# A change to a kernel

A Trainium2 kernel in raw Bass. Each change is traced through the code before it is run; then its result is given, and at the end why.

## The inputs

From the reference program:

~~~python
D_MODEL = 1024
BATCH = 1
SEQ = 512
DEPTH = 2
MLA_HEADS = 8
QK_NOPE_DIM = 64
QK_ROPE_DIM = 32
V_HEAD_DIM = 64
Q_LORA_RANK = 384
KV_LORA_RANK = 256
ROPE_THETA = 10000.0
Q_BLOCK = 128
MLA_WIDTH = MLA_HEADS * V_HEAD_DIM
POOL_WINDOWS = (2, 4, 8, 16)
POOL_GROUP_DIM = 64
POOL_WIDTH = len(POOL_WINDOWS) * POOL_GROUP_DIM
SG_HEADS = 4
SG_HEAD_DIM = 64
SG_WIDTH = SG_HEADS * SG_HEAD_DIM
SG_CHUNK = 128
D_MIX = MLA_WIDTH + POOL_WIDTH + SG_WIDTH
IN_COLS = Q_LORA_RANK + KV_LORA_RANK + QK_ROPE_DIM + POOL_WIDTH + 2 * SG_WIDTH
D_FF = -(-(8 * D_MODEL) // (3 * 256)) * 256
EPS = 1e-6
GRID_W = 64
CTX_LEN = 256
N_EVEN = (DEPTH + 1) // 2
N_ODD = DEPTH // 2
H_A = 4
DK_A = 128
DV_A = 128
H_B = 4
DK_B = 64
DV_B = 128
CONV_W = 3
CHUNK = 32
MIX_W = H_A * DV_A + H_B * DV_B
N_HEADS_C = 8
N_KV_C = 2
GROUP_C = N_HEADS_C // N_KV_C
HEAD_DIM = 128
AXIS_DIM = HEAD_DIM // 2
D_QKV_C = (N_HEADS_C + 2 * N_KV_C) * HEAD_DIM
D_FF_2 = ((8 * D_MODEL // 3 + 255) // 256) * 256
def setup_inputs(seed=0):
    out = dict(first_inputs(seed))
    for name, value in second_inputs(seed + 1).items():
        if name != "x":
            out[name + "_2"] = value
    return out
def setup_inputs(seed=0):
    import zlib
    import numpy as np
    out = dict(_drawn_inputs(seed))
    spreads = {}
    factors = {'q_norm': 8.0,
     'kv_norm': 6.834,
     'norm_g_2': 2.742,
     'hgrn_lb_2': 4.798,
     'ab_out_g_2': 8.0,
     'attn_qk_g_2': 8.0}
    for name, (base, spread) in spreads.items():
        noise = np.random.default_rng([zlib.crc32(name.encode()), seed]).standard_normal(out[name].shape)
        drawn = base * np.exp(spread * noise) if base else spread * noise
        out[name] = __import__('jax').numpy.asarray(drawn.astype(out[name].dtype))
    for name, factor in factors.items():
        out[name] = (out[name] * factor).astype(out[name].dtype)
    return out
~~~

## The kernel

This version passes the check below. Parts that the changes do not touch are left out, as marked.

~~~python
from contextlib import ExitStack, contextmanager
import numpy as np
import concourse.bass as bass
from concourse import mybir
F32 = mybir.dt.float32
F32R = mybir.dt.float32r
I32 = mybir.dt.int32
ALU = mybir.AluOpType
ACT = mybir.ActivationFunctionType
AX = mybir.AxisListType
P = 128
T = 512
TC = 256
D = 1024
KD = D // P
# ... lines 16 to 18 left out
NH, NOPE, VD = 8, 64, 64
# ... lines 20 to 29 left out
HA = 4
DKB = 64
class Tally:
    def __init__(self, known):
        self.known, self.n, self.marks, self.bodies, self.loop = known, {}, {}, {}, {}
    def did(self, engine, *names):
        self.n[engine] = self.n.get(engine, 0) + 1
        self.also(engine, *names)
        return 1
    def also(self, engine, *names):
        where = self.loop.get(engine)
        for name in names:
            self.marks[engine, name] = (self.n[engine], where[0] if where else None)
    def at(self, engine, name, i=None):
        marks, bodies = self.known
        if not marks:
            return 1
        n, loop = marks[engine, name]
        if loop is None:
            return n
        body, times = bodies[engine, loop]
        return n + (times - 1 if i is None else i) * body
# ... lines 52 to 66 left out
    def turns(self, engine, handle, name, times, done=0):
# ... lines 68 to 93 left out
    axis, half = 64, 32
# ... lines 95 to 125 left out
    at, parts = {}, []
    for name, a in cols.items():
        a = np.ascontiguousarray(a, np.float32)
        at[name] = (sum(x.shape[1] for x in parts), a.shape[1])
        parts.append(a)
    return np.concatenate(parts, axis=1), at
def build(nc, a, out, scratch, known):
    tally = Tally(known)
    did, at, now = tally.did, tally.at, tally.now
    ctx = ExitStack()
    with ctx:
# ... lines 137 to 148 left out
        def lay(start, *wanted):
            made = []
            for name, shape, dtype in wanted:
                made.append(place(name, shape, dtype, start))
                start += (size(shape) + 31) // 32 * 32
            return (*made, start)
        xT = keep("xT", [P, KD, T])
        hH, hL = keep("hH", [P, KD, T], F32R), keep("hL", [P, KD, T], F32R)
# ... lines 157 to 159 left out
        sq = keep("sq", [P, 2, T])
        ht = keep("ht", [P, 2, T])
        rstd = keep("rstd", [P, T])
        ncol, eps = keep("ncol", [P, 40]), keep("eps", [P, 1])
        ident, ones = keep("ident", [P, P]), keep("ones", [P, P])
# ... lines 165 to 174 left out
        conv, g_ab, g_qk, gate_b = keep("conv", [P, 3, 4]), keep("g_ab", [P, KD]), keep("g_qk", [P, 2]), keep("gate_b", [16, 1])
# ... lines 176 to 188 left out
        vtok, _ = lay(end, ("vtok", [P, 4, NH * VD], F32))
        pm, pt0, send = lay(vend, ("pm", [P, 4, T], F32), ("pt0", [P, 4, T], F32))
        pt1, _ = lay(latents, ("pt1", [P, 4, T], F32))
        pt = (pt0, pt1)
        prow, vstage = lay(vend, ("prow", [P, 2, T + 2 * PAD], F32))
        pw, pd, vr, _ = lay(vstage, ("pw", [P, 2, T + 2 * PAD], F32), ("pd", [P, 2, T], F32), ("vr", [P, 16], F32))
        vsq, _ = lay(vstage, ("vsq", [P, 4 * SGW], F32))
        qT, kend = lay(send, ("qT", [P, NH, T], F32))
        kT, end1 = lay(kend, ("kT", [P, NH, T], F32))
        posi, posf, posn, _ = lay(send, ("posi", [P, T], I32), ("posf", [P, T], F32), ("posn", [P, T], F32))
        smx, _ = lay(end1, ("smx", [P, 4, 4], F32))
        FH, FL, silu, _ = lay(stage, ("FH", [P, QUARTERS[0], T], F32R), ("FL", [P, QUARTERS[0], T], F32R), ("silu", [P, 2, T], F32))
        w_s, w_sT, w_p, sgrow, _ = lay(stage + 76 * 1024, ("w_s", [P, 4, P], F32), ("w_sT", [P, 4, P], F32),
                                       ("w_p", [P, 2, P], F32), ("sgrow", [P, SGW], F32))
# ... lines 203 to 207 left out
        place_r, _ = lay(lasting2 - size([P, P]) - size([P, 8, P]), ("place_r", [P, 8, P], F32R))
        silu1, _ = lay(arena, ("silu1", [P, 2, T], F32))
        FH1, FL1, ctxend = lay(lasting2, ("FH1", [P, QUARTERS[0], T], F32R), ("FL1", [P, QUARTERS[0], T], F32R))
        cH, cL, ctxT1, _ = lay(lasting2, ("cH", [P, KD, TC], F32R), ("cL", [P, KD, TC], F32R), ("ctxT1", [P, KD, TC], F32))
        ctxin2, _ = lay(lasting2, ("ctxin2", [P, 2, D], F32))
        ctxin, _ = lay(stage + 76 * 1024, ("ctxin", [P, 2, D], F32))
# ... lines 214 to 216 left out
        class Latent:
            def __init__(self):
                N = T
                self.n, self.N, self.sc = "t", N, N // P
                f = lambda name, *shape: (f"t_{name}", [P, *shape], F32)
                fr = lambda name, *shape: (f"t_{name}", [P, *shape], F32R)
                self.qa, self.ga, self.gb, s0, s1, self.va, self.vb, self.qb, self.kb, self.bg, last = lay(
                    lasting2, f("qa", HA, N), f("ga", HA, N), f("gb", HA, N), f("s0", HA, N), f("s1", HA, N), f("va", N // P, 4 * P),
                    f("vb", N // P, HA, P + 4), f("qb", 2, N), f("kb", 2, N), f("bg", N))
                self.s = (s0, s1)
# ... lines 227 to 233 stand in the diff
                self.both = [lay(part + k * row, fr(x, N))[0] for k, x in ((0, "rb_both"), (1, "wi_both"))]
                inner = h_region + 14 * 1024
                self.states, logs = [], inner
                for z in range(2):
                    states, logs = lay(logs, f(f"states{z}", TC // CHUNK + 1, P))
# ... lines 239 to 247 stand in the diff
                assert e <= part
                self.silu = ht
                self.y2, _ = lay(adaend, f("y2", KD, N))
        class Pass:
            def __init__(self, n, N, start):
                self.n, self.N = n, N
                f = lambda name, *shape: (f"{n}_{name}", [P, *shape], F32)
                fr = lambda name, *shape: (f"{n}_{name}", [P, *shape], F32R)
                self.FH, self.FL, self.silu, e = lay(start, fr("FH", QUARTERS[0], N), fr("FL", QUARTERS[0], N), f("silu", 2, N))
                self.y2, _ = lay(adaend, f("y2", KD, N))
                assert e <= adaend
        class ContextPass:
            def __init__(self):
# ... lines 261 to 263 left out
                fr = lambda name, *shape: (f"c_{name}", [P, *shape], F32R)
# ... lines 265 to 282 left out
                self.colA, self.colW, self.ktb, self.kw, cs0, self.st0, _ = lay(
                    r, f("colA", N // P, 64), f("colW", N // P, 64), f("ktb", 2, N), f("kw", N // P, 64), f("cs0", N // P + 1, 2 * P), f("st0", N))
                self.cs, self.st = (cs0, cs1), (self.st0, self.st1)
                self.FH, self.FL, self.silu, e = lay(h_region, fr("FH", QUARTERS[0], N), fr("FL", QUARTERS[0], N), f("silu", 2, N))
                assert e <= h_region + 14 * 1024
                self.y2, _ = lay(PT_.last, f("y2", KD, N))
                self.nH, self.nL, _ = lay(lowest, fr("nH", KD, N), fr("nL", KD, N))
                self.kH, self.kL, e = lay(arena + size([P, 2, TC]) + size([P, 2, 2 * P]), fr("kH", KD, N), fr("kL", KD, N))
                assert e <= lasting2
        PT_ = Latent()
        PC = ContextPass()
        gained, _ = lay(ctxend + 24 * 1024, ("gained", [P, 4, T], F32))
        ctxT, _ = lay(PT_.part, ("ctxT", [P, KD, TC], F32))
# ... lines 296 to 302 stand in the diff
            ("ptj", [P, 2, T + TC], F32), ("cos2", [P, T], F32), ("sin2", [P, T], F32), ("swap2", [P, P], F32), ("jcol", [P, 4, 8], F32))
        j_y, _ = lay(j_end, ("j_y", [P, KD, T], F32))
        PM = Pass("m", T, lasting)
        xin, _ = lay(latents, ("xin", [P, 4, D], F32))
        xtok, _ = lay(lasting + 28 * 1024, ("xtok", [P, 4, D], F32))
        gdiag, _ = lay(arena, ("gdiag", [P, KD, P], F32))
        G = [ctx.enter_context(nc.psum_tensor(f"G{i}", [P, 512], F32)) for i in range(4)]
        S = [ctx.enter_context(nc.psum_tensor(f"S{i}", [P, 512], F32)) for i in range(2)]
        M = [ctx.enter_context(nc.psum_tensor(f"M{i}", [P, 512], F32)) for i in range(2)]
# ... lines 312 to 321 left out
        pe_done, act_done, dve_done = sem("pe_done"), sem("act_done"), sem("dve_done")
# ... lines 323 to 387 left out
        UNITS = 4 * HA
        def unit(u):
            h, d, p = u // 4, u // 2 % 2, u % 2
            half = 1 - p if d else p
            return h, d, p, half, slice(half * TC, half * TC + TC)
# ... lines 393 to 614 left out
        def _(act):
            def here():
                return now("act")
# ... lines 618 to 635 left out
            stats_before = [None]
            def root(n, count, width, bank=M[0]):
                if n in ("t.n2", "m.n2", "m.n1"):
                    act.wait_ge(pe_done, at("pe", f"{n}.sq{KD - 1}"))
                    nc.scalar.activation(rstd[0:1, :], M[0][0:1, :], ACT.Copy).then_inc(act_done, did("act", f"{n}.row"))
                act.wait_ge(pe_done, at("pe", f"{n}.sum"))
                if root_before[0]:
                    act.wait_ge(pe_done, at("pe", root_before[0]))
                nc.scalar.activation(bank[:, 0:count], bank[:, 0:count], ACT.Sqrt, bias=eps[:, 0:1], scale=1.0 / width).then_inc(act_done, did("act", f"{n}.root"))
                root_before[0] = f"{n}.bc"
            root_before = [None]
# ... lines 647 to 692 left out
            def first_mixing(l):
# ... lines 694 to 766 left out
                def exponents(s):
# ... lines 768 to 770 left out
                    nc.scalar.activation(pm[:, s % 4, :], SCORES[s % 4][:, :], ACT.Exp, bias=smx[:, s % 4, 1:2], scale=MLA_SCALE,
                                         accum_out=smx[:, s % 4, 2:3]).then_inc(act_done, did("act", f"{n}.exp{s}"))
# ... lines 773 to 794 left out
            def context_columns(x_fresh):
# ... lines 796 to 800 left out
                def gate(d, j):
# ... lines 802 to 1085 left out
            def latent_recurrence():
# ... lines 1087 to 1095 left out
                def decays(u):
                    e1, e2 = (ht[:, i, u % 2 * TC:u % 2 * TC + TC] for i in range(2))
                    act.wait_ge(dve_done, at("dve", f"t.A{u}.x"))
                    nc.scalar.activation(e2, e1, ACT.Exp, scale=-1.0).then_inc(act_done, did("act", f"t.A{u}.e2"))
# ... lines 1100 to 1102 left out
                def keys(u):
                    act.wait_ge(pe_done, at("pe", f"t.A{u}.a"))
                    if u:
                        act.wait_ge(pe_done, at("pe", f"t.A{u - 1}.kv"))
                    nc.scalar.activation(rstd[:, 0:TC], G[2][:, 0:TC], ACT.Copy).then_inc(act_done, did("act", f"t.A{u}.kt"))
                logs(0)
                for s in range(-2, UNITS + 2):
                    if 0 <= s < UNITS:
# ... lines 1111 to 1113 left out
                    if s + 2 < UNITS:
                        decays(s + 2)
                    if s < UNITS + 1:
                        yield
                for k, bank in enumerate((M[0], M[1])):
                    act.wait_ge(pe_done, at("pe", f"t.ktb{k}"))
                    nc.scalar.activation(ps.ktb[:, k, :], bank[:, :], ACT.Copy).then_inc(act_done, did("act", f"t.ktb{k}"))
                act.wait_ge(pe_done, at("pe", f"t.A{UNITS - 1}.o"))
# ... lines 1122 to 1128 stand in the diff
                        if u == 0:
                            act.wait_ge(dve_done, at("dve", "t.colA"))
                        for q in range(2):
# ... lines 1132 to 1154 stand in the diff
                act.dma_start(ctxT[:, :, :].rearrange("p k t -> p (k t)"), scratch[1]).then_inc(ctx_back, 16)
            def ended_square(k):
                if k == 0:
                    act.wait_ge(pe_done, at("pe", stats_before[0]))
# ... lines 1159 to 1161 left out
                nc.scalar.activation(HALF_SLOTS[k], PC.y2[:, k, :], ACT.Square).then_inc(act_done, did("act", f"c.y2.sq{k}"))
            def key_values():
# ... lines 1164 to 1183 left out
                for g in range(2):
                    act.wait_ge(pe_done, at("pe", "k.k1"))
                    nc.scalar.activation(kc[:, g, :], S[0][:, g * TC:g * TC + TC], ACT.Copy).then_inc(act_done, did("act", f"k.k{g}"))
                hi(c + 3)
                for k in range(TC // P):
                    act.wait_ge(pe_done, at("pe", "k.v1"))
                    nc.scalar.activation(vc[:, k, :], S[1][:, k * 2 * P:k * 2 * P + 2 * P], ACT.Copy).then_inc(act_done, did("act", f"k.v{k}"))
                yield
                act.wait_ge(act_done, at("act", "k.k1"))
                act.wait_ge(dve_done, at("dve", f"k.n1.L{KD - 1}"))
                nc.scalar.activation(sq[:, 0, :], kc[:, :, :].rearrange("p g t -> p (g t)"), ACT.Square).then_inc(act_done, did("act", "k.nk.sq"))
# ... lines 1195 to 1197 left out
            def projected(n, y, N, K, after=()):
                c = first[f"{n}.o"]
                for k in range(K):
                    act.wait_ge(pe_done, at("pe", f"{n}.o{k}"))
                    nc.scalar.activation(y[:, k, :], G[k % 4][:, 0:N], ACT.Copy).then_inc(act_done, did("act", f"{n}.y{k}"))
# ... lines 1203 to 1249 left out
            turned = lambda g: j_qc[:, g, :] if g < NH else j_kl[:, g - NH, :]
# ... lines 1251 to 1276 left out
            for s in range(4 * NH + 4):
# ... lines 1278 to 1287 left out
                if s < 4 * NH:
# ... lines 1289 to 1291 left out
                    for b, (lo_, w, src) in enumerate(((0, TC, M[s % 2]), (TC, T, S[s % 2]))):
                        nc.scalar.activation(j_pm[:, s % 4, lo_:lo_ + w], src[:, 0:w], ACT.Exp, bias=jcol[:, s % 4, 3:4], scale=J_SCALE,
                                             accum_out=jcol[:, s % 4, 4 + b:5 + b]).then_inc(act_done, did("act", f"m.exp{s}"))
# ... lines 1295 to 1298 left out
        def _(dve):
            V = nc.vector
            def here():
                return now("dve")
# ... lines 1303 to 1324 left out
            def norming(n, K, src, gain, H, L, cols=T, shift=None, temp=ht):
                def rest(k):
                    dve.wait_ge(act_done, at("act", f"{n}.H{k}"))
                    if shift:
                        V.scalar_tensor_tensor(L[:, k, 0:cols], scaled_rows(n, temp, k, cols), shift(k), H[:, k, 0:cols].bitcast(F32), ALU.add, ALU.subtract)\
                            .then_inc(dve_done, did("dve", f"{n}.L{k}"))
                    else:
                        V.tensor_tensor(L[:, k, 0:cols], scaled_rows(n, temp, k, cols), H[:, k, 0:cols].bitcast(F32), ALU.subtract)\
                            .then_inc(dve_done, did("dve", f"{n}.L{k}"))
# ... lines 1334 to 1349 left out
            def modulation(c):
# ... lines 1351 to 1355 left out
                l, block, vs, weights, sums = piece(h // 2)
# ... lines 1357 to 1611 left out
                def own(ins, name):
                    return ins.then_inc(dve_done, did("dve", f"c.{name}"))
# ... lines 1614 to 1651 left out
            def context_recurrence():
                ps, N, nsc, nch = PC, TC, PC.sc, PC.ch
                def own(ins, name):
                    return ins.then_inc(dve_done, did("dve", f"c.{name}"))
# ... lines 1656 to 1670 left out
                def decays(z):
                    h, d = divmod(z, 2)
                    m, b = f"A{h}{d}", (ps.b0, ps.b1)[d]
                    way = slice(None, None, -1) if d else slice(None)
# ... lines 1675 to 1739 left out
                own(V.tensor_copy(lf, S[0][64:128, 0:N]), "fr")
# ... lines 1741 to 1750 left out
                for d in range(2):
                    r = slice(32 * d, 32 * d + 32)
                    way = slice(None, None, -1) if d else slice(None)
# ... lines 1754 to 1808 left out
                def out_b(z):
                    h, d = divmod(z, 2)
                    m = f"B{h}{d}"
                    dve.wait_ge(pe_done, at("pe", f"c.{m}.o"))
                    dve.wait_ge(dve_done, here())
                    own(V.tensor_scalar(low, M[0][:, N:2 * N], -1.0, None, ALU.mult), f"{m}.neg")
                    dve.wait_ge(dve_done, here())
                    own(V.tensor_tensor(low, low, S[1][:, N:2 * N], ALU.max), f"{m}.low")
                    dve.wait_ge(dve_done, here())
                    own(V.tensor_tensor(low, low, M[0][:, N:2 * N], ALU.max), f"{m}.low2")
                    dve.wait_ge(dve_done, here())
                    own(V.reciprocal(low, low), f"{m}.inv")
                    dve.wait_ge(dve_done, here())
                    if d == 0:
                        own(V.tensor_tensor(ps.ob[:, h, :], M[0][:, 0:N], low, ALU.mult), f"{m}.o")
                    else:
                        own(V.tensor_tensor(low, M[0][:, 0:N], low, ALU.mult), f"{m}.oo")
                        dve.wait_ge(dve_done, here())
                        own(V.tensor_tensor(ps.ob[:, h, :], ps.ob[:, h, :], low, ALU.add), f"{m}.o")
# ... lines 1828 to 1841 left out
                gates_of = lambda k: ps.ga[:, k, :] if k < HA else ps.gb[:, k - HA, :]
# ... lines 1843 to 1855 left out
                def rest(k):
                    dve.wait_ge(act_done, at("act", f"c.m.H{k}"))
                    own(V.tensor_tensor(hL[:, k, 0:N], ht[:, k % 2, 0:N], hH[:, k, 0:N].bitcast(F32), ALU.subtract), f"m.L{k}")
# ... lines 1859 to 1931 left out
            def own(ins, name):
                return ins.then_inc(dve_done, did("dve", f"t.{name}"))
# ... lines 1934 to 1974 left out
            def gate_rows():
# ... lines 1976 to 1980 left out
                own(V.tensor_copy(lf, S[0][64:128, :]), "fr")
# ... lines 1982 to 1986 left out
                for d in range(2):
                    r = slice(32 * d, 32 * d + 32)
                    way = slice(None, None, -1) if d else slice(None)
# ... lines 1990 to 2007 left out
            def context_feed_forward(between):
                ps, total = PC, PC.y2
                for q, count in enumerate(QUARTERS):
                    for j in range(count):
# ... lines 2012 to 2014 left out
                        up, gate = bank[:, TC:2 * TC], ps.silu[:, t % 2, :]
# ... lines 2016 to 2033 left out
            def latent_recurrence():
# ... lines 2035 to 2042 left out
                def decays(u):
                    h, d, p, half, cut = unit(u)
                    b, e1, steps, mids = ps.logs[:, h % 2, d, cut], e1_of(u), ps.steps[:, u % 4, :], ps.mids[:, d, :]
                    way = slice(None, None, -1) if d else slice(None)
# ... lines 2047 to 2073 left out
                def states_a(u):
                    h, d, p, half, _ = unit(u)
                    states = ps.states[u % 2]
                    before = ps.states[1 - u % 2][:, nch, :] if p else carryA[:, d, h, :]
# ... lines 2078 to 2127 left out
                def keys_b(u):
# ... lines 2129 to 2131 left out
                    else:
                        dve.wait_ge(pe_done, at("pe", f"t.B{u - 1}.kv"))
# ... lines 2134 to 2137 left out
                def states_b(u):
                    h, d, p, half, _ = unit(u)
                    rows, cs, carry = places(h), ps.cs[u % 2], carryB[:, d, h // 2, 0:P + 1]
                    dve.wait_ge(pe_done, at("pe", f"t.B{u}.kv"))
# ... lines 2142 to 2148 left out
                def sums_b(u):
                    h, d, p, half, _ = unit(u)
                    bank, dcol, ways = M[u % 2][:, :].rearrange("p (q c) -> p q c", q=2), ps.dcol[:, u % 2, :], ps.ways[:, h % 2, :, :]
                    dve.wait_ge(pe_done, at("pe", f"t.B{u}.o"))
                    dve.wait_ge(dve_done, here())
                    own(V.scalar_tensor_tensor(dcol, bank[:, :, P], -1.0, ps.colE[:, 2 * half:2 * half + 2, 32 * d + h], ALU.mult, ALU.max), f"B{u}.low")
                    dve.wait_ge(dve_done, here())
                    own(V.tensor_tensor(dcol, dcol, bank[:, :, P], ALU.max), f"B{u}.low2")
                    dve.wait_ge(dve_done, here())
                    own(V.reciprocal(dcol, dcol), f"B{u}.inv")
                    dve.wait_ge(dve_done, here())
                    for q in range(2):
                        way = ways[:, 2 * half + q, :]
                        if d:
# ... lines 2163 to 2215 stand in the diff
                    dve.wait_ge(dve_done, at("dve", f"c.y2.ad{k - 1}"))
                V.tensor_tensor(HALF_SLOTS[0], HALF_SLOTS[0], HALF_SLOTS[k], ALU.add).then_inc(dve_done, did("dve", f"c.y2.ad{k}"))
            def key_values():
# ... lines 2219 to 2226 left out
                dve.wait_ge(pe_done, at("pe", "c.y2.bc"))
# ... lines 2228 to 2237 left out
                dve.wait_ge(pe_done, at("pe", "k.n1.bc"))
# ... lines 2239 to 2242 left out
                dve.wait_ge(act_done, at("act", "k.nk.root"))
                dve.wait_ge(dve_done, here())
                V.reciprocal(ncol[:, 0:4], M[0][:, 0:4]).then_inc(dve_done, did("dve", "k.nk.rec"))
                yield
                dve.wait_ge(pe_done, at("pe", "k.nk.bc"))
# ... lines 2248 to 2250 left out
            dve.wait_ge(pe_done, at("pe", "t.n1.bc"))
# ... lines 2252 to 2261 left out
            turned = lambda g: j_qc[:, g, :] if g < NH else j_kl[:, g - NH, :]
# ... lines 2263 to 2297 left out
            for s in range(4 * NH + 4):
# ... lines 2299 to 2318 left out
                if 1 <= s <= 4 * NH:
# ... lines 2320 to 2324 left out
                    V.reciprocal(col[:, 7:8], col[:, 6:7]).then_inc(dve_done, did("dve", f"m.rs_{q}"))
# ... lines 2326 to 2334 left out
            def last_gains():
                for k in range(KD):
                    yield
                    V.tensor_scalar(gdiag[:, k, :], ident[:, :], gain("m", 3)(k), None, ALU.mult).then_inc(dve_done, did("dve", f"gdiag{k}"))
            second_half(PM, xT, "m", last_gains())
        @block.tensor
        def _(pe):
# ... lines 2342 to 2348 left out
            def streamed(c, groups, joint=False):
                pe.wait_ge(weights_hi, 2 * c + 2)
                for i, (dst, K, view, X, mark) in enumerate(groups):
                    for k in range(K):
                        high, low = X(k)
# ... lines 2354 to 2367 left out
                            last = mm(dst, x, y, start=(k == 0 and j == 0 and not (joint and i)), stop=(k == K - 1 and j == 2 and not (joint and i == 0)))
                        if k == K - 1:
                            last.then_inc(pe_done, did("pe", mark))
# ... lines 2371 to 2376 stand in the diff
                return lambda k: (view(WH[c % 2], k), view(WL[c % 2], k))
            def features(H, L, cols=T):
                return lambda k: (H[:, k, 0:cols], L[:, k, 0:cols])
            def chunk(c):
                pe.wait_ge(weights_lo, 2 * c + 2)
            stats_before = [None]
# ... lines 2383 to 2398 left out
            def added_columns(n, K, cols=T):
# ... lines 2400 to 2405 left out
                last.then_inc(pe_done, did("pe", f"{n}.sum"))
# ... lines 2407 to 2410 left out
            def row_columns(n):
# ... lines 2412 to 2414 left out
                last.then_inc(pe_done, did("pe", f"{n}.sum"))
# ... lines 2416 to 2445 left out
            def to_all(dst, col):
                for t in range(dst.shape[-1] // P):
                    last = mm(dst[:, t * P:t * P + P], ncol[:, col + t:col + t + 1].broadcast_to([P, P]), ident[:, :], start=True, stop=True)
                return last
# ... lines 2450 to 2458 left out
            def sums(p):
# ... lines 2460 to 2471 left out
            def feed_forward(n, N=T, FH=FH, FL=FL, freed=(), between=iter(())):
                X = features(hH, hL, N)
# ... lines 2474 to 2516 left out
            def lowered(c, outs, count, X, lows, joint=False):
                part = lambda w, k, cols, o: w[c % 2][:, k * cols + o:k * cols + o + P]
                pe.wait_ge(weights_hi, 2 * c + 2)
                for ks in (range(count - 2), range(count - 2, count - 1), range(count - 1, count)):
                    if lows and ks[0] >= count - 2:
                        pe.wait_ge(dve_done, at("dve", lows[ks[0] - count]))
                    for i, (dst, cols, o, mark) in enumerate(outs):
                        for k in ks:
                            high, low = X(k)
# ... lines 2526 to 2535 left out
            def first_mixing(l):
# ... lines 2537 to 2542 left out
                X = features(hH, hL)
# ... lines 2544 to 2665 left out
            def out_pair(n, j):
                c = first[f"{n}.o"] + j
                chunk(c)
                if j == 0:
                    rest = [k for k in range(KD) if k != NH // 2 - 1]
# ... lines 2671 to 2732 left out
            def columns(ps, H, L, opened, order, after):
                n, N, nsc = ps.n, ps.N, ps.sc
                c = first[f"{n}.ab"]
                X = features(H, L, N)
# ... lines 2737 to 2785 left out
            def context_recurrence():
# ... lines 2787 to 2855 left out
                def rows_b(z):
                    h, d = divmod(z, 2)
                    m, to_all, half = f"c.B{h}{d}", place_r[:, 4 * d + h, :], slice(64 * (h % 2), 64 * (h % 2) + 64)
# ... lines 2859 to 2872 left out
                def out_b(z):
                    h, d = divmod(z, 2)
                    m, half, st, qw, cs = f"c.B{h}{d}", slice(64 * (h % 2), 64 * (h % 2) + 64), ps.st[z % 2], queries[z % 3], ps.cs[z % 2]
                    mm(S[1][:, N:2 * N], place_r[:, 4 * d + h, :], both_em, start=True, stop=True)
                    for q in range(nsc):
                        t = nsc - 1 - q if d else q
                        cut, cut1 = slice(q * P, q * P + P), slice(N + q * P, N + q * P + P)
                        mm(M[0][:, cut], ps.vb[:, q, h * P:h * P + P], st[:, cut], start=True, stop=False)
                        mm(M[0][:, cut], cs[half, t, 0:P], qw[half, cut], start=False, stop=True)
                        mm(M[0][:, cut1], ones[:, :], st[:, cut], start=True, stop=False)
                        last = mm(M[0][:, cut1], cs[half, t, P:2 * P], qw[half, cut], start=False, stop=True)
                    last.then_inc(pe_done, did("pe", f"{m}.o"))
# ... lines 2885 to 2932 left out
            def context_feed_forward(between):
                X = features(PC.nH, PC.nL, TC)
# ... lines 2935 to 2973 left out
            def latent_recurrence():
# ... lines 2975 to 3000 left out
                def out_a(u):
                    h, d, p, half, _ = unit(u)
                    seen = pieces(sq[:, u % 4 // 2, :], u)
                    before = ps.states[1 - u % 2][:, nch, :] if p else carryA[:, d, h, :]
# ... lines 3005 to 3026 left out
                pe.wait_ge(dve_done, at("dve", f"t.A{UNITS - 1}.s"))
# ... lines 3028 to 3031 left out
                for k, bank in enumerate((M[0], M[1])):
                    for q in range(4):
                        last = nc.tensor.transpose(bank[:, q * P:q * P + P], ps.kb[:, k, q * P:q * P + P], ident[:, :])
                    last.then_inc(pe_done, did("pe", f"t.ktb{k}"))
# ... lines 3036 to 3038 left out
                def rows_b(u):
# ... lines 3040 to 3043 left out
                    else:
                        pe.wait_ge(dve_done, at("dve", "t.colE"))
# ... lines 3046 to 3051 left out
                def pairs_b(u):
                    h, d, p, half, _ = unit(u)
                    rows = places(h)
                    pe.wait_ge(dve_done, at("dve", f"t.B{u}.kw"))
                    if u:
                        pe.wait_ge(dve_done, at("dve", f"t.B{u - 1}.c"))
                    for q in range(2):
                        last = mm(S[0][rows, q * TC:q * TC + P + 1], ps.kw[:, q, :], ps.vb[:, 2 * half + q, h, 0:P + 1], start=True, stop=True)
                    last.then_inc(pe_done, did("pe", f"t.B{u}.kv"))
                def out_b(u):
                    h, d, p, half, _ = unit(u)
                    rows, st, qw, cs = places(h), pieces(ht[:, 1, :], u), queries[u % 3], ps.cs[u % 2]
                    pe.wait_ge(dve_done, at("dve", f"t.B{u}.c"))
                    pe.wait_ge(dve_done, at("dve", f"t.B{u}.st"))
                    if u >= 2:
                        pe.wait_ge(dve_done, at("dve", f"t.B{u - 2}.way"))
                    for q in range(2):
                        t = 1 - q if d else q
                        cut, dst = slice(q * P, q * P + P), M[u % 2][:, q * TC:q * TC + P + 1]
# ... lines 3071 to 3100 stand in the diff
                pe.wait_ge(act_done, at("act", f"t.hs{k}"))
                for t in range(4):
                    o = HEAD_COLS + 4 * k + t
                    last = mm(S[0][:, o:o + 1], rstd[:, t * P:t * P + P], ones[:, 0:1], start=True, stop=True)
                last.then_inc(pe_done, did("pe", f"t.hs{k}"))
# ... lines 3106 to 3120 stand in the diff
                for t in range(TC // P):
                    last = mm(M[0][:, t:t + 1], HALF_SLOTS[0][:, t * P:t * P + P], ones[:, 0:1], start=True, stop=True)
                last.then_inc(pe_done, did("pe", "c.y2.sum"))
                stats_before[0] = "c.y2.rec"
            def key_values():
# ... lines 3126 to 3129 left out
                pe.wait_ge(dve_done, at("dve", "c.y2.rec"))
                to_all(S[0][:, 0:TC], 0).then_inc(pe_done, did("pe", "c.y2.bc"))
# ... lines 3132 to 3138 left out
                X = features(PC.kH, PC.kL, TC)
# ... lines 3140 to 3153 left out
                pe.wait_ge(dve_done, at("dve", stats_before[0]))
                for t in range(4):
                    last = mm(M[0][:, t:t + 1], sq[:, 0, t * P:t * P + P], ones[:, 0:1], start=True, stop=True)
                last.then_inc(pe_done, did("pe", "k.nk.sum"))
                stats_before[0] = "k.nk.rec"
                yield
                pe.wait_ge(dve_done, at("dve", "k.nk.rec"))
                to_all(M[1][:, :], 0).then_inc(pe_done, did("pe", "k.nk.bc"))
# ... lines 3162 to 3174 stand in the diff
                        chunk(c)
                    if k >= 4:
                        pe.wait_ge(act_done, at("act", f"{n}.y{k - 4}"))
                    three(G[k % 4][:, 0:N], KD, weights_of(c, blocks(2 * P)(k % 2)), features(hH, hL, N)).then_inc(pe_done, did("pe", f"{n}.o{k}"))
                    if k % 2 == 1:
                        tally.also("pe", f"used.{c}")
# ... lines 3181 to 3193 left out
            def final_sums():
# ... lines 3195 to 3203 left out
                last.then_inc(pe_done, did("pe", "fin.sum"))
            def final_spread():
                pe.wait_ge(dve_done, at("dve", "t.n1.rec"))
                to_all(M[0][:, :], 0).then_inc(pe_done, did("pe", "fin.bc"))
                to_all(M[1][:, :], 4).then_inc(pe_done, did("pe", "t.n1.bc"))
                stats_before[0] = f"fin.{KD - 1}"
            project_out("c", TC, ((3, final_sums), (4, final_spread), (5, lambda: context_again(2)), (7, lambda: context_again(3))))
# ... lines 3211 to 3217 stand in the diff
            c = first["m.qkv"]
            chunk(c)
            turned = lambda g: j_qc[:, g, :] if g < NH else j_kl[:, g - NH, :]
            def head_sums(i):
                pe.wait_ge(dve_done, at("dve", stats_before[0]))
# ... lines 3223 to 3226 left out
                last.then_inc(pe_done, did("pe", f"m.p{i}.sum"))
                stats_before[0] = f"m.p{i}.rec"
            def head_roots(i):
                pe.wait_ge(dve_done, at("dve", f"m.p{i}.rec"))
                if i:
                    pe.wait_ge(dve_done, at("dve", f"m.rot{HEADS[2 * i - 1]}"))
                for b in range(2):
                    to_all(S[b][:, :], 4 * b).then_inc(pe_done, did("pe", f"m.nb{HEADS[2 * i + b]}"))
                tally.also("pe", f"m.p{i}.bc")
            def swap(i):
# ... lines 3237 to 3241 left out
                for b, bank in enumerate((G[2], G[3]) if i == NH // 2 else (M[1], S[0])):
                    g = HEADS[2 * i + b]
                    mm(bank[:, :], swap2[:, :], turned(g), start=True, stop=True).then_inc(pe_done, did("pe", f"m.swap{g}"))
# ... lines 3245 to 3248 left out
            for i in range(1, last_pair + 1):
                chunk(c + i)
                for b in range(2):
# ... lines 3252 to 3254 left out
                    three(G[j % 4][:, :], KD, weights_of(c + i, blocks(2 * P)(b)), features(hH, hL)).then_inc(pe_done, did("pe", f"m.h{HEADS[j]}"))
# ... lines 3256 to 3358 left out
    table, at = tables()
# ... lines 3360 to 3369 left out
    _, known = program(({}, {}))
# ... lines 3371 to 3373 left out
~~~

## The check

Each version is built for the chip and then run in the instruction-level simulator with its race detector on. The run must end, and the outputs must be finite and agree with the reference within bounds. A version can fail by a data race, a semaphore race, a deadlock, NaN or inf, wrong values, a read of memory that it has not written, or a refusal by the build. The simulator fills memory that was never written with NaN and refuses most reads of bytes that still belong to an earlier tile. The race detector takes semaphore waits and drains, with what follows from them, as order. Queue order serves between TensorE's matmuls and transposes, except in the row-tile case below; on another engine it does not order a compute instruction's write after an earlier compute instruction's read, whatever the distance. It also counts as data races, when nothing orders them, two engines on one PSUM bank and 32-partition quadrant, reads included; two matmuls from different row tiles of one tiling mode into one bank and quadrant; and two Pool instructions in which different Q7 cores both read or both write the same 16 partitions, the cores being counted from each operand's start partition. A wait on an engine's compute instruction covers its earlier compute instructions. Most reads of SBUF or PSUM bytes last written under another tensor's name are refused, padding included.

## Change 1, to the kernel above

~~~diff
--- before.py
+++ after.py
@@ -227,7 +227,7 @@
                 part = lasting2 + 3 * size([P, HA, N])
                 whole = part + 2 * size([P, HA, N])
                 self.braw, _ = lay(last, f("braw", HA, N + 2))
-                self.ob, _ = lay(whole, f("ob", HA, N))
+                self.ways, _ = lay(whole, f("both", 2, N // P, P))
                 self.y, _ = lay(whole, f("y", KD, N))
                 self.last, self.part = last, part
                 row = size([P, N])
@@ -239,9 +239,9 @@
                     self.states.append(states)
                 self.logs, self.mids, self.steps, e = lay(logs, f("logs", 2, 2, N), f("mids", 2, N // CHUNK + 2), f("steps", 4, TC // CHUNK))
                 assert e <= h_region + 2 * size([P, KD, T]), (e, h_region)
-                self.colA, self.colW, self.colE, self.ktb, self.kw, cs0, cs1, self.dcol, self.ways, e = lay(
+                self.colA, self.colW, self.colE, self.ktb, self.kw, cs0, cs1, self.dcol, e = lay(
                     inner, f("colA", N // P, 64), f("colW", N // P, 64), f("colE", N // P, 64), f("ktb", 2, N), f("kw", 2, 64),
-                    f("cs0", 2, P + 4), f("cs1", 2, P + 4), f("dcol", 2, 2), f("both", 2, N // P, P))
+                    f("cs0", 2, P + 4), f("cs1", 2, P + 4), f("dcol", 2, 2))
                 assert e <= h_region + 2 * size([P, KD, T]), (e, h_region)
                 self.cs = (cs0, cs1)
                 self.FH, self.FL, e = lay(lasting2, fr("FH", QUARTERS[0], N), fr("FL", QUARTERS[0], N))
@@ -296,7 +296,7 @@
         ra_wk, rb_em, _ = lay(arena, ("ra_wk", [P, T], F32), ("rb_em", [P, T], F32))
         held = {"ra": ra_wk[0:64, :], "wk": ra_wk[64:128, :], "rb": rb_em[0:64, :], "em": rb_em[64:128, :], "wi": PT_.bg[0:64, :],
                 "ig": ht[0:64, 0, :], "lf": ht[0:64, 1, :], "e": sq[0:64, 0, :], "bl": sq[0:64, 1, :], "m": rstd[0:64, :]}
-        HEAD_SLOTS = {0: 0, 1: 1, 2: 2, 3: 3, 7: 4, 11: 5, 15: 6}
+        SPREAD_SLOTS = {9: 0, 10: 1, 13: 2, 14: 3}
         HEAD_COLS = 160
         j_kl, j_vl, j_qc, j_pm, j_ptj, cos2, sin2, swap2, jcol, j_end = lay(
             lasting, ("kl", [P, 2, T], F32), ("vl", [P, 4, 2 * P], F32), ("qc", [P, NH, T], F32), ("pj", [P, 4, T + TC], F32),
@@ -1122,7 +1122,7 @@
                 for name, dst in zip(("rb", "wi"), ps.both):
                     nc.scalar.activation(dst[0:64, :], held[name], ACT.Copy).then_inc(act_done, did("act", f"t.{name}.H"))
                 yield
-                for u in range(UNITS + 3):
+                for u in range(UNITS + 2):
                     if u < UNITS:
                         h, d, p, half, _ = unit(u)
                         act.wait_ge(dve_done, at("dve", f"t.B{u}.x"))
@@ -1132,23 +1132,50 @@
                             t = ht[:, 0, u % 2 * TC + q * P:u % 2 * TC + q * P + P]
                             nc.scalar.activation(t, t, ACT.Exp, bias=ps.colA[:, 2 * half + q, 32 * d + h:32 * d + h + 1])\
                                 .then_inc(act_done, did("act", f"t.B{u}.e{q}"))
-                    if u in HEAD_SLOTS:
-                        head_square(HEAD_SLOTS[u])
+                    if u < HA:
+                        head_square(u)
+                    if u == HA + 1:
+                        act.wait_ge(dve_done, at("dve", "t.h.sums"))
+                        nc.scalar.activation(ncol[:, 0:16], ncol[:, 0:16], ACT.Sqrt, bias=eps[:, 0:1], scale=1.0 / P)\
+                            .then_inc(act_done, did("act", "t.h.root"))
+                    if u >= 3 and unit(u - 3)[1]:
+                        row_squares(u - 3)
+                    if u >= 6 and u % 4 == 2:
+                        row_root(u // 4 - 1)
                     yield
             def head_square(k):
-                act.wait_ge(dve_done, at("dve", f"t.B{4 * (k - HA) + 3}.o" if k >= HA else f"t.A{UNITS - 1}.o"))
+                act.wait_ge(dve_done, at("dve", f"t.A{UNITS - 1}.o"))
                 if k:
                     act.wait_ge(pe_done, at("pe", f"t.hs{k - 1}"))
-                o = PT_.qa[:, k, :] if k < HA else PT_.ob[:, k - HA, :]
-                nc.scalar.activation(rstd[:, :], o, ACT.Square).then_inc(act_done, did("act", f"t.hs{k}"))
+                nc.scalar.activation(rstd[:, :], PT_.qa[:, k, :], ACT.Square).then_inc(act_done, did("act", f"t.hs{k}"))
+            def row_squares(u):
+                h, _, _, half, _ = unit(u)
+                act.wait_ge(dve_done, at("dve", f"t.B{u}.way"))
+                if h:
+                    act.wait_ge(dve_done, at("dve", f"t.hr{h - 1}"))
+                for q in range(2 * half, 2 * half + 2):
+                    act.wait_ge(act_done, here())
+                    nc.scalar.activation(rstd[:, 0:P], PT_.ways[:, h % 2, q, :], ACT.Square, accum_out=ncol[:, 16 + q:17 + q])\
+                        .then_inc(act_done, did("act", f"t.B{u}.sq"))
+            def row_root(h):
+                act.wait_ge(act_done, here())
+                nc.scalar.activation(ncol[:, 20:24], ncol[:, 16:20], ACT.Sqrt, bias=eps[:, 0:1], scale=1.0 / P).then_inc(act_done, did("act", f"t.hr{h}"))
             def latent_heads():
-                ps, N, nsc = PT_, T, PT_.sc
-                head_square(KD - 1)
-                root("t.h", KD * nsc, P, S[0][:, HEAD_COLS:HEAD_COLS + KD * nsc])
-                stats_before[0] = "t.h.sum"
-                for k in range(KD):
+                def high(k):
                     act.wait_ge(dve_done, at("dve", f"t.h{k}"))
-                    nc.scalar.activation(hH[:, k, :], ht[:, k % 2, :], ACT.Copy).then_inc(act_done, did("act", f"t.m.H{k}"))
+                    if k == 0:
+                        act.wait_ge(pe_done, at("pe", "c.dn.last"))
+                    gate = PT_.ga[:, k, :] if k < HA else PT_.gb[:, k - HA, :]
+                    nc.scalar.activation(hH[:, k, :], gate, ACT.Copy).then_inc(act_done, did("act", f"t.m.H{k}"))
+                nc.scalar.activation(ncol[:, 24:25], eps[:, 0:1], ACT.Sqrt, bias=eps[:, 0:1], scale=1.0).then_inc(act_done, did("act", "sqrt2"))
+                high(0)
+                high(1)
+                row_squares(UNITS - 1)
+                row_root(HA - 1)
+                for k in range(2, KD):
+                    high(k)
+                stats_before[0] = f"t.hs{HA - 1}"
+                root_before[0] = f"t.hb{HA - 1}"
             def rows_back():
                 act.wait_ge(pe_done, at("pe", f"c.up{FT - 1}"))
                 act.dma_start(xT[:, :, :].rearrange("p k t -> p (k t)"), scratch[0]).then_inc(x_back, 16)
@@ -2163,53 +2190,63 @@
                             own(V.scalar_tensor_tensor(way, bank[:, q, 0:P], dcol[:, q:q + 1], way, ALU.mult, ALU.add), f"B{u}.way")
                         else:
                             own(V.tensor_scalar(way, bank[:, q, 0:P], dcol[:, q:q + 1], None, ALU.mult), f"B{u}.way")
-                def out_b(u):
-                    h, d, p, half, cut = unit(u)
-                    if d:
-                        dve.wait_ge(pe_done, at("pe", f"t.B{u}.turned"))
-                        own(V.tensor_copy(ps.ob[:, h, cut], S[1][:, p * TC:p * TC + TC]), f"B{u}.o")
                 def kept_b(u):
                     dve.wait_ge(act_done, at("act", f"t.B{u}.e1"))
                     own(V.tensor_tensor(st_of(u), x_of(u), G[3][:, unit(u)[4]], ALU.mult), f"B{u}.st")
                 yield
-                for s in range(UNITS + 3):
+                for s in range(UNITS + 2):
                     if s < UNITS:
                         weights_b(s)
                         keys_b(s)
+                    if s == HA + 1:
+                        dve.wait_ge(pe_done, at("pe", f"t.B{s - 1}.kv"))
+                        own(V.tensor_copy(ncol[:, 0:16], S[0][:, HEAD_COLS:HEAD_COLS + 16]), "h.sums")
                     if 0 <= s - 1 < UNITS:
                         states_b(s - 1)
                     if 0 <= s - 2 < UNITS:
                         sums_b(s - 2)
                     if s < UNITS:
                         kept_b(s)
-                    if 0 <= s - 3 < UNITS:
-                        out_b(s - 3)
-                    if s in HEAD_SLOTS:
-                        head_gate(HEAD_SLOTS[s])
+                    if s < HA:
+                        head_gate(s)
+                    if s == HA + 2:
+                        dve.wait_ge(act_done, at("act", "t.h.root"))
+                        own(V.reciprocal(ncol[:, 0:16], ncol[:, 0:16]), "h.rec")
+                    if s in SPREAD_SLOTS:
+                        spread_head(SPREAD_SLOTS[s])
+                    if s >= 7 and s % 4 == 3:
+                        scaled_rows_b(s // 4 - 1)
+                    if s >= 8 and s % 4 == 0:
+                        turned_head(s // 4 - 2)
                     yield
             def head_gate(k):
-                gate = PT_.ga[:, k, :] if k < HA else PT_.gb[:, k - HA, :]
-                o = PT_.qa[:, k, :] if k < HA else PT_.ob[:, k - HA, :]
-                dve.wait_ge(dve_done, here())
-                own(V.scalar_tensor_tensor(gate, o, g_ab[:, k:k + 1], gate, ALU.mult, ALU.mult), f"hg{k}")
+                gate = PT_.ga[:, k, :]
+                dve.wait_ge(dve_done, here())
+                own(V.scalar_tensor_tensor(gate, PT_.qa[:, k, :], g_ab[:, k:k + 1], gate, ALU.mult, ALU.mult), f"hg{k}")
+            def spread_head(k):
+                gate = PT_.ga[:, k, :]
+                dve.wait_ge(pe_done, at("pe", f"t.hb{k}"))
+                own(V.tensor_tensor(gate, gate, S[1][:, :], ALU.mult), f"h{k}")
+            def scaled_rows_b(h):
+                dve.wait_ge(act_done, at("act", f"t.hr{h}"))
+                own(V.reciprocal(ncol[:, 28:32], ncol[:, 20:24]), f"hr{h}")
+                dve.wait_ge(dve_done, here())
+                for q in range(4):
+                    way = PT_.ways[:, h % 2, q, :]
+                    own(V.tensor_scalar(way, way, ncol[:, 28 + q:29 + q], None, ALU.mult), f"hw{h}")
+            def turned_head(h):
+                gate = PT_.gb[:, h, :]
+                dve.wait_ge(pe_done, at("pe", f"t.turned{h}"))
+                own(V.scalar_tensor_tensor(gate, S[1][:, :], g_ab[:, HA + h:HA + h + 1], gate, ALU.mult, ALU.mult), f"h{HA + h}")
             def latent_heads():
-                ps, N, nsc = PT_, T, PT_.sc
-                gates_of = lambda k: ps.ga[:, k, :] if k < HA else ps.gb[:, k - HA, :]
-                head_gate(KD - 1)
-                dve.wait_ge(act_done, at("act", "t.h.root"))
-                dve.wait_ge(dve_done, here())
-                own(V.reciprocal(ncol[:, 0:KD * nsc], S[0][:, HEAD_COLS:HEAD_COLS + KD * nsc]), "h.rec")
-                def rest(k):
+                for k in range(KD):
+                    if k == 3:
+                        scaled_rows_b(HA - 1)
+                    if k == 4:
+                        turned_head(HA - 1)
+                    gate = PT_.ga[:, k, :] if k < HA else PT_.gb[:, k - HA, :]
                     dve.wait_ge(act_done, at("act", f"t.m.H{k}"))
-                    own(V.tensor_tensor(hL[:, k, :], ht[:, k % 2, :], hH[:, k, :].bitcast(F32), ALU.subtract), f"m.L{k}")
-                for k in range(KD):
-                    dve.wait_ge(pe_done, at("pe", f"t.hb{k}"))
-                    if k >= 2:
-                        dve.wait_ge(dve_done, at("dve", f"t.m.L{k - 2}"))
-                    own(V.tensor_tensor(ht[:, k % 2, :], gates_of(k), (*G, *S, *M)[k][:, :], ALU.mult), f"h{k}")
-                    if k >= 1:
-                        rest(k - 1)
-                rest(KD - 1)
+                    own(V.tensor_tensor(hL[:, k, :], gate, hH[:, k, :].bitcast(F32), ALU.subtract), f"m.L{k}")
             def ended_sum(k):
                 dve.wait_ge(act_done, at("act", f"c.y2.sq{k}"))
                 if k > 1:
@@ -2371,6 +2408,8 @@
             def came(n, k):
                 if n == "b0.n1" and k == KD // 2:
                     pe.wait_ge(weights_lo, 2)
+                if n == "t.m" and k == 3:
+                    turned_head(HA - 1)
                 pe.wait_ge(act_done, at("act", f"{n}.H{k}"))
                 pe.wait_ge(dve_done, at("dve", f"{n}.L{k}"))
             def weights_of(c, view):
@@ -3071,30 +3110,31 @@
                         mm(dst, st[:, cut], ps.vb[:, 2 * half + q, h, 0:P + 1], start=True, stop=False)
                         last = mm(dst, qw[rows, cut], cs[rows, t, 0:P + 1], start=False, stop=True)
                     last.then_inc(pe_done, did("pe", f"t.B{u}.o"))
-                def turned_b(u):
-                    h, d, p, half, _ = unit(u)
-                    if d == 0:
-                        return
-                    pe.wait_ge(dve_done, at("dve", f"t.B{u}.way"))
-                    if u >= 3:
-                        before = u - 1 if p else u - 3
-                        pe.wait_ge(dve_done, at("dve", f"t.B{before}.o"))
-                    for q in range(2):
-                        o = p * TC + q * P
-                        last = nc.tensor.transpose(S[1][:, o:o + P], ps.ways[:, h % 2, 2 * half + q, :], ident[:, :])
-                    last.then_inc(pe_done, did("pe", f"t.B{u}.turned"))
-                for s in range(UNITS + 3):
-                    if s - 1 in HEAD_SLOTS:
-                        head_sum(HEAD_SLOTS[s - 1], f"t.B{s - 2}.c" if s >= 2 else None)
+                for s in range(UNITS + 2):
+                    if 1 <= s <= HA:
+                        head_sum(s - 1, f"t.B{s - 2}.c" if s >= 2 else None)
                     if 0 <= s - 1 < UNITS:
                         pairs_b(s - 1)
                     if 0 <= s - 2 < UNITS:
                         out_b(s - 2)
-                    if 0 <= s - 3 < UNITS:
-                        turned_b(s - 3)
+                    if s in SPREAD_SLOTS:
+                        spread_head(SPREAD_SLOTS[s])
+                    if s >= 8 and s % 4 == 0:
+                        turned_head(s // 4 - 2)
                     if s < UNITS:
                         rows_b(s)
                     yield
+            SCORE_READERS = ("t.fr", "t.h4", "t.h0", "t.h1", "t.h5", "t.h2", "t.h3", "t.h6")
+            def spread_head(k):
+                pe.wait_ge(dve_done, at("dve", "t.h.rec"))
+                pe.wait_ge(dve_done, at("dve", SCORE_READERS[SCORE_READERS.index(f"t.h{k}") - 1]))
+                to_all(S[1][:, :], 4 * k).then_inc(pe_done, did("pe", f"t.hb{k}"))
+            def turned_head(h):
+                pe.wait_ge(dve_done, at("dve", f"t.hw{h}"))
+                pe.wait_ge(dve_done, at("dve", SCORE_READERS[SCORE_READERS.index(f"t.h{HA + h}") - 1] if h < HA - 1 else SCORE_READERS[-1]))
+                for q in range(4):
+                    last = nc.tensor.transpose(S[1][:, q * P:q * P + P], PT_.ways[:, h % 2, q, :], ident[:, :])
+                last.then_inc(pe_done, did("pe", f"t.turned{h}"))
             def head_sum(k, read):
                 if read:
                     pe.wait_ge(dve_done, at("dve", read))
@@ -3106,15 +3146,6 @@
             def gate_product():
                 pe.wait_ge(act_done, at("act", "t.bg"))
                 mm(S[0][:, :], gates[0:16, :], PT_.bg[0:16, :], start=True, stop=True).then_inc(pe_done, did("pe", "t.gates"))
-            def latent_heads():
-                pe.wait_ge(dve_done, at("dve", f"t.B{UNITS - 1}.o"))
-                head_sum(KD - 1, f"t.B{UNITS - 1}.c")
-                tally.also("pe", "t.h.sum")
-                stats_before[0] = "t.h.rec"
-                pe.wait_ge(dve_done, at("dve", "t.h.rec"))
-                for k, bank in enumerate((*G, *S, *M)):
-                    to_all(bank[:, :], k * 4).then_inc(pe_done, did("pe", f"t.hb{k}"))
-                tally.also("pe", "t.h.bc")
             def ended_columns():
                 pe.wait_ge(dve_done, at("dve", stats_before[0]))
                 pe.wait_ge(dve_done, at("dve", f"c.y2.ad{KD - 1}"))
@@ -3162,13 +3193,9 @@
             def project_out(n, N, after=()):
                 c = first[f"{n}.o"]
                 if n != "m":
-                    if n == "t":
-                        pe.wait_ge(dve_done, at("dve", f"{n}.h1"))
                     chunk(c)
                     opening(f"{n}.m", KD, [(G[b][:, 0:N], weights_of(c, blocks(2 * P)(b)), features(hH, hL, N), f"{n}.o{b}") for b in range(2)])
                     tally.also("pe", f"used.{c}")
-                    if n == "t":
-                        pe.wait_ge(dve_done, at("dve", f"{n}.h3"))
                 for k in range(2, KD):
                     c = first[f"{n}.o"] + k // 2
                     if k % 2 == 0:
@@ -3211,7 +3238,7 @@
             columns(PT_, hH, hL, "t.n1", (), ((2, lambda: feature_sums("c.y1", KD, TC)), (3, lambda: spread_roots("c.y1", TC)),
                                               (5, lambda: feature_sums("c.n2", KD, TC)), (6, lambda: spread_roots("c.n2", TC)), (13, gate_product)))
             context_feed_forward(latent_recurrence())
-            latent_heads()
+            stats_before[0] = f"t.B{UNITS - 1}.way"
             project_out("t", T)
             second_half(PT_, key_values())
             stats("m.n1", KD)
~~~

### Trace

1. The hunks in order.
 - Layout: `ob` at `whole` goes. `ways` (name `t_both`, [P,2,4,128], 4 KiB per partition) moves there from behind `dcol`.
 - `HEAD_SLOTS` becomes `SPREAD_SLOTS = {9:0, 10:1, 13:2, 14:3}`.
 - ACT: loop of 18 trips instead of 19; head squares 0..3 in `rstd`; root of `ncol[:,0:16]`; `row_squares` into `ncol[16:20]`; `row_root` into `ncol[20:24]`; `latent_heads` rewritten.
 - DVE: `out_b` goes; `h.sums`, `h.rec`, `spread_head`, `scaled_rows_b`, `turned_head` come; low halves read the gates instead of `ht`.
 - PE: `came` gains a transpose at k=3; `turned_b` and `latent_heads` go; spread and turned use S[1].
 - `project_out` loses two waits; `stats_before` becomes `t.B15.way`.

2. Place of `ways`. `whole` = lasting2 + 24 KiB + 16 KiB, past qa, ga, gb, s0 and s1, so it is the first 4 KiB of `va`. The first write is `sums_b(0)` at s=2, behind `pe.t.B0.o`, which follows every A matmul on PE. Each `way` is written whole at d=0 before d=1 reads it, so no byte is read under the name of `va`. `ps.y` shares the bytes, but y0 waits `t.o0`, which follows the last transposes. No clash.

3. Is slot h%2 of `ways` reused too soon? Head 2 first writes at `sums_b(8)`, s=10. Head 0 is squared by ACT at u=5 and 6, scaled by DVE at s=7 after `t.hr0`, and transposed by PE at s=8. DVE `turned_head(0)` at s=8 waits `t.turned0`, before s=10. Head 3 against head 1: turned at s=12, written from s=14. Closed by `dve.wait_ge(pe_done, at("pe", f"t.turned{h}"))`.

4. Loop ranges. `row_squares(u-3)` runs at u=5,6 (units 2,3), 9,10, 13,14 and 17 (unit 14); unit 15 is taken in `latent_heads`. `row_root` runs at u=6, 10, 14 for heads 0, 1, 2, each after the second pair of squares; head 3 is in `latent_heads`. `scaled_rows_b` runs at s=7, 11, 15 and `turned_head` at 8, 12, 16, with head 3 in the tail. For d=1, p=0 gives half 1 and p=1 gives half 0, so all four columns 16..19 are filled.

5. `rstd`: does ACT overwrite it while PE still sums head 3? `head_sum(3)` is at PE s=4. ACT at u=5 first waits `t.h.sums`, and DVE waits `t.B4.kv`, issued on PE at s=5 after that sum. ACT's own successive writes have `act.wait_ge(act_done, here())`. Ordered.

6. `ncol`. Columns 0..15 pass DVE copy, ACT root, DVE reciprocal, PE spread, with a wait at each handover. Columns 16..19 for head h are rewritten only after `t.hr{h-1}` on DVE, which itself waited for ACT's root of head h-1; the same wait frees 20..23. Columns 28..31: does DVE `hr{h}` overwrite them while `hw{h-1}` still reads, with only queue order between? `hr{h}` waits ACT `hr{h}`, which follows `B{4h+2}.way`, issued on DVE at s=4h+4, after `hw{h-1}` at s=4h+3. A wait covers earlier instructions, so the order holds. Column 24 is written by the table-warming square root and belongs to no sum.

7. `h.sums` reads S[0] columns 160..175. Pair outputs occupy 0..128 and 256..384, and the Trainium skill's PSUM page says that a starting matmul clears bits over the bank, not data, so the head sums survive. For a bank conflict, the next S[0] writer is `pairs_b(5)`, which waits `t.B4.c`, issued on DVE after `h.sums` in s=5. Ordered.

8. S[1] as a single buffer. Its readers in DVE order are h4 (s=8), h0 (9), h1 (10), h5 (12), h2 (13), h3 (14), h6 (16), h7 (tail), which is exactly `SCORE_READERS`. The PE writer of each waits the entry before it; head 3's transposes wait h6. The first waits `t.fr`; the removed code already wrote this bank from s=5, while the new first write is at s=8. Each DVE instruction has one PSUM input. No collision.

9. Deadlock? New PE waits at step s look at DVE step s-1 or older: s=8 needs hw0 from 7, s=9 needs h4 from 8, s=14 needs h2 from 13. DVE's new waits at step s need PE of step s only, and ACT of step s-1 (`hr0` at u=6 for s=7; root at u=5 for s=6). ACT u=5 needs `h.sums`, which DVE issues before `kept_b(5)`, the instruction that waits ACT's exponentials. ACT u=9 needs `hr0` from s=7 and `B6.way` from s=8. No cycle.

10. Tail. ACT does high(0), high(1), squares of unit 15, `hr3`, then high(2) on. DVE does L0, L1, L2, `hw3`, L3, `turned_head(3)`, L4. PE takes k=0..2, then `turned_head(3)` needs hw3, which DVE issues before L3; DVE's h7 then needs only these transposes. ACT high(7) waits h7. It runs through.

11. hH 0..6 are `c_FH`, `c_FL` and the context `silu` (14 KiB); `act.wait_ge(pe_done, at("pe", "c.dn.last"))` frees them now that h0 is early. The line that marks `c.dn.last` is left out. hH 7 is colA and colW, freed through h7. hL 0 covers colE and the start of ktb: `dve.wait_ge(dve_done, here())` after `B15.low` orders that read. hL 2 reaches kw and cs0, hL 3 cs0, cs1 and dcol (bytes 24128 on): `B15.o` was waited by DVE, and `hr3` implies `B15.way` finished before L3. All freed.

12. The dropped G-bank waits on h1 and h3 guarded spreads that no longer go to G. `opening` waits H0 and L0; these follow ACT's and DVE's whole context feed-forward and recurrence, so their bank readers are done. M[0]'s last reader is covered by `t.B15.way`.

13. ACT's `stats_before` is `t.hs3`, early. Could `ended_square` overwrite `rstd` or `sq` too soon? The call site is left out. Issued after ACT's `high(7)`, it follows h7, hence all recurrence readers. `root_before` names `t.hb3`, which PE marks.

14. Values. Heads 0..3: gate × o × g, then × 1/rms spread by token columns 4k..4k+3. Heads 4..7: the token is on partitions, so the scale `ncol[28+q]` is per partition; transposed, then × g_ab × gate. Squares sum over 128 with scale 1/P. L is gate minus H. The algebra is unchanged.

15. Nothing found fails. The riskiest new access is the early write of hH over the context's FF halves, closed by the `c.dn.last` wait, with the single-bank S[1] chain next, closed by `SCORE_READERS`. What remains is in left-out lines: the `c.dn.last` mark, one call of `came` per k, and where `ended_square` is issued. The forecast is a pass.

Verdict before the run: it passes the check (chance of passing: 82 in 100).

### Result

The version passed the check. It also gave the right result on a Trainium2 chip.

## Why change 1 passed

A near version failed with a data race:

~~~text
PsumBankConflict: PSUM bank conflict (core 0): DVE READ(S0) and the earlier Activation READ(S0) both use PSUM bank 4, partitions 64-95, and nothing orders them: the earlier instruction is Activation instruction #1031 and engine DVE is only synchronized with Activation instructions through #1026.
Prior Instruction I-5460 : ACT Activation wait:S[pe_done]>=693 out=[dt.float32@ncol_61_set:[[40, 128], [1, 16]]] in=[dt.float32@S0_set+160:[[512, 128], [1, 16]], dt.float32@eps_62_set:[[1, 128], [1, 1]], 0.0078125, 0] func=ActivationFunctionType.Sqrt  update:S[act_done]++1
[cut]
~~~

From that version to this one:

~~~diff
--- before.py
+++ after.py
@@ -297,5 +297,5 @@
         held = {"ra": ra_wk[0:64, :], "wk": ra_wk[64:128, :], "rb": rb_em[0:64, :], "em": rb_em[64:128, :], "wi": PT_.bg[0:64, :],
                 "ig": ht[0:64, 0, :], "lf": ht[0:64, 1, :], "e": sq[0:64, 0, :], "bl": sq[0:64, 1, :], "m": rstd[0:64, :]}
-        SPREAD_SLOTS = {6: 0, 9: 1, 10: 2, 13: 3}
+        SPREAD_SLOTS = {9: 0, 10: 1, 13: 2, 14: 3}
         HEAD_COLS = 160
         j_kl, j_vl, j_qc, j_pm, j_ptj, cos2, sin2, swap2, jcol, j_end = lay(
@@ -1136,6 +1136,6 @@
                         head_square(u)
                     if u == HA + 1:
-                        act.wait_ge(pe_done, at("pe", f"t.hs{HA - 1}"))
-                        nc.scalar.activation(ncol[:, 0:16], S[0][:, HEAD_COLS:HEAD_COLS + 16], ACT.Sqrt, bias=eps[:, 0:1], scale=1.0 / P)\
+                        act.wait_ge(dve_done, at("dve", "t.h.sums"))
+                        nc.scalar.activation(ncol[:, 0:16], ncol[:, 0:16], ACT.Sqrt, bias=eps[:, 0:1], scale=1.0 / P)\
                             .then_inc(act_done, did("act", "t.h.root"))
                     if u >= 3 and unit(u - 3)[1]:
@@ -2199,4 +2199,7 @@
                         weights_b(s)
                         keys_b(s)
+                    if s == HA + 1:
+                        dve.wait_ge(pe_done, at("pe", f"t.B{s - 1}.kv"))
+                        own(V.tensor_copy(ncol[:, 0:16], S[0][:, HEAD_COLS:HEAD_COLS + 16]), "h.sums")
                     if 0 <= s - 1 < UNITS:
                         states_b(s - 1)
@@ -2207,5 +2210,5 @@
                     if s < HA:
                         head_gate(s)
-                    if s == HA + 1:
+                    if s == HA + 2:
                         dve.wait_ge(act_done, at("act", "t.h.root"))
                         own(V.reciprocal(ncol[:, 0:16], ncol[:, 0:16]), "h.rec")
@@ -3122,5 +3125,5 @@
                         rows_b(s)
                     yield
-            SCORE_READERS = ("t.fr", "t.h0", "t.h4", "t.h1", "t.h2", "t.h5", "t.h3", "t.h6")
+            SCORE_READERS = ("t.fr", "t.h4", "t.h0", "t.h1", "t.h5", "t.h2", "t.h3", "t.h6")
             def spread_head(k):
                 pe.wait_ge(dve_done, at("dve", "t.h.rec"))
~~~

The easiest place to break was the read of the head sums in S[0] columns 160 to 175. That bank also takes the pair outputs, which DVE reads in `states_b`. In the near version ACT read it directly, `S[0][:, HEAD_COLS:HEAD_COLS + 16]`, with only a PE wait added for it. The message names that Sqrt and a later DVE read of S0, with DVE synchronized with ACT only through #1026 while the Sqrt is #1031. The DVE read is likely the one in `states_b(4)`, whose printed wait is `t.B4.kv` on PE; the message does not name its line.

Here the read moves to DVE: `own(V.tensor_copy(ncol[:, 0:16], S[0][:, HEAD_COLS:HEAD_COLS + 16]), "h.sums")`, behind `t.B4.kv`. Both readers are now on one engine, and ACT works on SBUF after `t.h.sums`. The next PE writer, `pairs_b(5)`, waits `t.B4.c`, which DVE issues after `h.sums`.

The rule is the PSUM page's: two engines on one bank and quadrant collide, reads included. The message agrees. With the DVE copy placed before the root, `h.rec` moves to s=6. The first spread moves from slot 6 to 9, and `SCORE_READERS` follows the new order h4, h0, h1, h5, h2, h3, h6.

The trace in hindsight. Step 7 decided it: it asked about the conflict on S[0] and closed it with `t.B4.c`, though without noting that both readers of the bank are now on DVE. Step 8's order matches the slots when recounted, but its list is not "exactly `SCORE_READERS`": the tuple starts with `t.fr` and has no h7. The printed `t.fr` line, `own(V.tensor_copy(lf, S[0][64:128, :]), "fr")`, reads S[0] and comes before the recurrence; DVE's reads of S[1] before s=8 are covered by PE's wait on `t.hw0` in `turned_head(0)`.

Step 5 is false in "ACT's own successive writes have `act.wait_ge(act_done, here())`": that holds for `row_squares`, but `head_square` has no such wait; successive squares there wait `t.hs{k-1}` on PE instead. The conclusion stands.

Steps 8, 11 and 13 rested partly on left-out lines (the readers of S[1] before s=8, the `c.dn.last` mark, the call of `ended_square`); the pass settles these for the simulator, and the chip run gave the right result.

To carry over. When a change moves a PSUM read to another engine, look for every other engine's read of the same bank and quadrant, and find the wait that orders the two; a shared wait on the PE writer does not.
